# A change to a kernel

A Trainium2 kernel in Tile for eight cores. Each change is traced through the code before it is run; then its result is given, and at the end why.

## The inputs

From the reference program:

~~~python
D_MODEL = 1024
BATCH = 1
SEQ = 256
DEPTH = 2
D_MIX = D_MODEL
D_POOL = D_MIX // 2
D_HGRN = D_MIX - D_POOL
POOL_WINDOWS = (2, 4, 8, 16)
N_POOL_GROUPS = len(POOL_WINDOWS)
POOL_GROUP_DIM = D_POOL // N_POOL_GROUPS
HGRN_HEADS = 4
HGRN_HEAD_DIM = D_HGRN // HGRN_HEADS
CHUNK = 64
D_IN = D_POOL + 4 * D_HGRN
D_FF = ((8 * D_MODEL // 3 + 127) // 128) * 128
ALPHA = (2.0 * DEPTH) ** 0.25
BETA = (8.0 * DEPTH) ** -0.25
LN_EPS = 1e-5
RMS_EPS = 1e-6
kernel_name = "macaron_pool_hgrn2_deepnorm_hybrid"
_drawn_inputs = setup_float32
def setup_float32(seed: int = 0) -> dict:
    key = jax.random.key(0)
    ks = jax.random.split(key, 16)
    nrm = jax.random.normal
    f32 = jnp.float32
    x = nrm(ks[0], (BATCH, SEQ, D_MODEL), f32)
    w_in = nrm(ks[1], (DEPTH, D_MODEL, D_IN), f32) * D_MODEL ** -0.5
    pool_w = nrm(ks[2], (DEPTH, N_POOL_GROUPS, POOL_GROUP_DIM, POOL_GROUP_DIM), f32) * POOL_GROUP_DIM ** -0.5
    pool_scale = 1.0 + 0.02 * nrm(ks[3], (DEPTH, D_POOL), f32)
    lb_param = 0.5 * nrm(ks[4], (DEPTH, D_HGRN), f32)
    hgrn_norm_g = 1.0 + 0.02 * nrm(ks[5], (DEPTH, HGRN_HEAD_DIM), f32)
    w_out = nrm(ks[6], (DEPTH, D_MIX, D_MODEL), f32) * (D_MIX ** -0.5 * BETA)
    ffn1_gate = nrm(ks[7], (DEPTH, D_MODEL, D_FF), f32) * D_MODEL ** -0.5
    ffn1_up = nrm(ks[8], (DEPTH, D_MODEL, D_FF), f32) * D_MODEL ** -0.5
    ffn1_down = nrm(ks[9], (DEPTH, D_FF, D_MODEL), f32) * (D_FF ** -0.5 * BETA)
    ffn2_gate = nrm(ks[10], (DEPTH, D_MODEL, D_FF), f32) * D_MODEL ** -0.5
    ffn2_up = nrm(ks[11], (DEPTH, D_MODEL, D_FF), f32) * D_MODEL ** -0.5
    ffn2_down = nrm(ks[12], (DEPTH, D_FF, D_MODEL), f32) * (D_FF ** -0.5 * BETA)
    ln_g = 1.0 + 0.02 * nrm(ks[13], (DEPTH, 3, D_MODEL), f32)
    ln_b = 0.02 * nrm(ks[14], (DEPTH, 3, D_MODEL), f32)
    return {"x": x, "w_in": w_in, "pool_w": pool_w, "pool_scale": pool_scale, "lb_param": lb_param,
            "hgrn_norm_g": hgrn_norm_g, "w_out": w_out, "ffn1_gate": ffn1_gate, "ffn1_up": ffn1_up,
            "ffn1_down": ffn1_down, "ffn2_gate": ffn2_gate, "ffn2_up": ffn2_up, "ffn2_down": ffn2_down,
            "ln_g": ln_g, "ln_b": ln_b}
def setup_float32(seed=0):
    import zlib
    import numpy as np
    out = dict(_drawn_inputs(seed))
    spreads = {}
    factors = {'pool_scale': 8.0, 'hgrn_norm_g': 8.0}
    for name, (base, spread) in spreads.items():
        noise = np.random.default_rng([zlib.crc32(name.encode()), seed]).standard_normal(out[name].shape)
        drawn = base * np.exp(spread * noise) if base else spread * noise
        out[name] = __import__('jax').numpy.asarray(drawn.astype(out[name].dtype))
    for name, factor in factors.items():
        out[name] = (out[name] * factor).astype(out[name].dtype)
    return out
def setup_inputs():
    return {k: jnp.asarray(v).astype(jnp.bfloat16) for k, v in setup_float32(0).items()}
~~~

## The kernel

This version passes the check below.

~~~python
import ml_dtypes
import numpy as np
from concourse import mybir
import concourse.bass as bass
AF = mybir.ActivationFunctionType
ALU = mybir.AluOpType
BF = mybir.dt.bfloat16
F32 = mybir.dt.float32
I32 = mybir.dt.int32
ET = mybir.EngineType
GROUPS = [list(range(8))]
ALPHA = 4.0 ** 0.25
ALPHA_HI = float(np.float32(ALPHA).astype(ml_dtypes.bfloat16))
ALPHA_LO = ALPHA - ALPHA_HI
LN_EPS = 1e-5
RMS_EPS = 1e-6
FCH = [(0, 128), (128, 128), (256, 96)]
NLEV = 6
DEFER = ((0, 1), (0, 2), (1, 0), (1, 1))
AG_LOADS = {(0, 0, 0): 1.1, (0, 0, 1): 1.5}
def input_shard_spec():
    ax = ("core_a", "core_b", "hbm")
    col = (None, None, ax)
    row = (None, ax, None)
    return {
        "ffn1_gate": col, "ffn1_up": col, "ffn1_down": row,
        "ffn2_gate": col, "ffn2_up": col, "ffn2_down": row,
    }
def _const_table():
    eye = np.eye(128, dtype=np.float32)
    s = np.arange(128)
    a = s[:, None] % 32
    b = np.arange(32)[None, :]
    masks = [(a == b)]
    for l in range(1, NLEV):
        m = 2 ** (l - 1)
        masks.append(((a // m) % 2 == 0) & (b // m == a // m + 1))
    msk = np.stack(masks, 1).astype(np.float32).reshape(128, NLEV * 32)
    blk = (s[:, None] // 32 == np.arange(128)[None, :] // 32).astype(np.float32)
    return np.concatenate(
        [eye, 0.5 * eye, ALPHA_HI * eye, ALPHA_LO * eye,
         np.ones((128, 128), np.float32), np.full((128, 128), 1 / 1024, np.float32), msk, blk], 1).astype(ml_dtypes.bfloat16)
def _stat_table():
    b = np.kron(np.eye(16), np.ones((8, 8))) / 1024
    eps = np.zeros((128, 2))
    eps[:, 1] = LN_EPS
    return np.concatenate([b, eps], 1).astype(np.float32)
def _pool_table():
    out = np.zeros((4, 128, 3, 128), np.float32)
    for g, w in enumerate((2, 4, 8, 16)):
        m = np.zeros((256, 256), np.float32)
        for t in range(256):
            lo = max(0, t - w + 1)
            m[lo:t + 1, t] = 1.0 / min(t + 1, w)
            m[t, t] -= 1.0
        out[g, :, 0] = m[:128, :128]
        out[g, :, 1] = m[128:, 128:]
        out[g, :, 2] = m[:128, 128:]
    return out.reshape(4 * 128, 3 * 128).astype(ml_dtypes.bfloat16)
def kernel(tc, ins, outs):
    nc = tc.nc
    V, A, P, T = nc.vector, nc.scalar, nc.gpsimd, nc.tensor
    pid = nc.partition_id()
    head = pid // 2
    other = pid + 1 - (pid % 2) * 2
    stab = nc.inline_tensor(_stat_table(), name="stab")
    ctab = nc.inline_tensor(_const_table(), name="ctab")
    ptab = nc.inline_tensor(_pool_table(), name="ptab")
    import contextlib
    st = contextlib.ExitStack()
    with st:
        sb = st.enter_context(tc.sbuf_pool(name="sb", bufs=1))
        wk = st.enter_context(tc.sbuf_pool(name="wk", bufs=1))
        ps = st.enter_context(tc.psum_pool(name="ps", bufs=2))
        ps1 = st.enter_context(tc.psum_pool(name="ps1", bufs=1))
        NC = 128 * 7 + NLEV * 32
        cst = sb.tile([128, NC], BF, name="cst")
        eye, half_eye = cst[:, 0:128], cst[:, 128:256]
        alpha_hi, alpha_lo = cst[:, 256:384], cst[:, 384:512]
        ones1 = cst[:, 512:640]
        ones_d = cst[:, 640:768]
        msk = cst[:, 768:768 + NLEV * 32]
        blk = cst[:, 768 + NLEV * 32:NC]
        stt = sb.tile([128, 130], F32, name="stt")
        sumb, epsc = stt[:, 0:128], stt[:, 128:130]
        zero = sb.tile([128, 512], BF, name="zero")
        V.memset(zero[:], 0.0)
        pm = sb.tile([128, 3, 128], BF, name="pm")
        vec = sb.tile([128, 128], BF, name="vec")
        xin = sb.tile([128, 2, 1024], BF, name="xin")
        xv = ins["x"][0].rearrange("(h t) d -> t h d", h=2)
        dummy = sb.tile([128, 8], BF, name="dummy")
        A.activation(dummy[:], zero[:, 0:8], AF.Silu)
        nc.scalar.dma_start(out=cst[:, 0:128], in_=ctab[:, 0:128])
        nc.sync.dma_start(out=xin[:, 0, :], in_=xv[:, 0, :])
        V.memset(vec[:], 0.0)
        nc.scalar.dma_start(out=vec[0:48, :], in_=ins["ln_g"].rearrange("l i (q f) -> (l i q) f", q=8))
        nc.scalar.dma_start(out=vec[48:96, :], in_=ins["ln_b"].rearrange("l i (q f) -> (l i q) f", q=8))
        nc.scalar.dma_start(out=vec[96:98, :], in_=ins["lb_param"][:, bass.ds(head * 128, 128)])
        nc.scalar.dma_start(out=vec[98:100, 0:64], in_=ins["hgrn_norm_g"][:, bass.ds((pid % 2) * 64, 64)])
        nc.scalar.dma_start(out=vec[98:100, 64:128], in_=ins["pool_scale"][:, bass.ds(pid * 64, 64)])
        W, loads = {}, []
        def ld(cost, out, in_, name=""):
            loads.append((cost, out, in_, name))
        def load_ffn(l, f):
            wg = sb.tile([128, 8, 352], BF, name=f"wg{l}{f}")
            wu = sb.tile([128, 8, 352], BF, name=f"wu{l}{f}")
            wd = sb.tile([128, 3, 1024], BF, name=f"wd{l}{f}")
            g = ins[f"ffn{f}_gate"][l].rearrange("(k p) f -> p k f", p=128)
            u = ins[f"ffn{f}_up"][l].rearrange("(k p) f -> p k f", p=128)
            def down():
                d = ins[f"ffn{f}_down"][l]
                for k in range(2):
                    ld(0.8, wd[:, k, :], d[128 * k:128 * k + 128, :], f"wd{l}{f}")
                ld(0.6, wd[0:96, 2, :], d[256:352, :], f"wd{l}{f}")
            if (l, f) in ((0, 2), (1, 1)):
                down()
            step = 4 if (l, f) == (0, 1) else 2
            for k in range(0, 8, step):
                ld(0.27 * step, wg[:, k:k + step, :], g[:, k:k + step, :], f"wg{l}{f}")
            if (l, f) == (0, 1):
                ld(0.8, xin[:, 1, :], xv[:, 1, :])
            for k in range(0, 8, step):
                ld(0.27 * step, wu[:, k:k + step, :], u[:, k:k + step, :], f"wu{l}{f}")
            if (l, f) not in ((0, 2), (1, 1)):
                down()
            W[l, f] = (wg, wu, wd)
        def load_mix(l):
            w = ins["w_in"][l].rearrange("(k p) f -> p k f", p=128)
            wf = sb.tile([128, 8, 128], BF, name=f"wf{l}")
            wq = sb.tile([128, 8, 128], BF, name=f"wq{l}")
            wsg = sb.tile([128, 8, 64], BF, name=f"wsg{l}")
            wvu = sb.tile([128, 8, 256], BF, name=f"wvu{l}")
            wo = sb.tile([128, 1024], BF, name=f"wo{l}")
            pw = sb.tile([128, 64], BF, name=f"pw{l}")
            for t, c in ((wf, 1024), (wq, 512)):
                for a in (0, 4):
                    ld(0.73, t[:, a:a + 4, :], w[:, a:a + 4, bass.ds(head * 128 + c, 128)])
            ld(0.73, wvu[:, :, 0:64], w[:, :, bass.ds(pid * 64 + 1536, 64)])
            ld(0.73, wvu[:, :, 64:128], w[:, :, bass.ds(other * 64 + 1536, 64)])
            ld(0.73, wsg[:], w[:, :, bass.ds(pid * 64 + 2048, 64)])
            for a in (0, 4):
                ld(0.73, wvu[:, a:a + 4, 128:256], w[:, a:a + 4, bass.ds(head * 128, 128)])
            pwv = ins["pool_w"][l].rearrange("g c d -> (g c) d")
            ld(0.1, pw[:], pwv[bass.ds(head * 128, 128), bass.ds((pid % 2) * 64, 64)])
            if l == 0:
                ld(0.3, pm[:], ptab[:, :].rearrange("(g s) (k t) -> g s k t", g=4, k=3)[bass.ds(head, 1)].squeeze(0))
            ld(0.38, wo[0:64, :], ins["w_out"][l][bass.ds(pid * 64 + 512, 64), :])
            ld(0.38, wo[64:128, :], ins["w_out"][l][bass.ds(pid * 64, 64), :])
            W[l, "m"] = (wf, wq, wsg, wvu, wo, pw)
        def after(i, dep):
            tc.add_manual_dep(i.ins, dep.ins.name, mybir.DependencyInfo(
                mybir.DependencyClass.Sync, mybir.DependencyReason.DATA), reason="pace")
        def issue(us, dep=None):
            while loads and us > 0:
                cost, out, in_, _ = loads.pop(0)
                i = nc.sync.dma_start(out=out, in_=in_)
                if dep is not None:
                    after(i, dep)
                us -= cost
        def tick(op):
            issue(mark.get("pace", 0.5), op)
        load_ffn(0, 1)
        issue(100)
        def late_consts():
            nc.scalar.dma_start(out=cst[:, 128:NC], in_=ctab[:, 128:NC])
            nc.scalar.dma_start(out=stt[:], in_=stab[:, :])
        load_mix(0)
        issue(4.3)
        load_ffn(0, 2)
        load_ffn(1, 1)
        at = [i for i, x in enumerate(loads) if x[3] == "wd02"][-1] + 1
        early = [x for x in loads if x[3] == "wd11"]
        loads[:] = loads[:at] + early + [x for x in loads[at:] if x[3] != "wd11"]
        load_mix(1)
        load_ffn(1, 2)
        vecT = sb.tile([128, 128], F32, name="vecT")
        lbt = sb.tile([128, 2], F32, name="lbt")
        lbc = sb.tile([128, 2], F32, name="lbc")
        bTb = sb.tile([128, 48], BF, name="bTb")
        bcen = sb.tile([128, 6, 8], F32, name="bcen")
        k375 = sb.tile([1, 1], F32, name="k375")
        V.memset(k375[:], 0.375)
        gtab = {}
        def setup_vec():
            p = ps1.tile([128, 512], F32, tag="z", name="vps")
            T.matmul(p[:, 0:128], vec[:], eye, start=True, stop=True)
            A.copy(vecT[:], p[:, 0:128])
            A.copy(bTb[:], p[:, 48:96])
            for l, i in DEFER:
                for h in range(2):
                    c0 = (l * 3 + i) * 8
                    P.tensor_copy(bufs["ag", l, i, h][:, 128, :], bTb[:, c0:c0 + 8])
        def setup_late():
            p = ps.tile([128, 512], F32, tag="dn", name="vps", bufs=3)
            b3 = bTb[:].rearrange("p (n q) -> p n q", q=8)
            for q in range(8):
                T.matmul(p[:, 256:262], ones_d, b3[:, :, q], start=(q == 0), stop=(q == 7))
            V.tensor_tensor(bcen[:], vecT[:, 48:96].rearrange("p (n q) -> p n q", q=8),
                            p[:, 256:262].unsqueeze(2).broadcast_to([128, 6, 8]), op=ALU.subtract)
            V.tensor_tensor(lbt[:, 0:1], vecT[:, 97:98], vecT[:, 96:97], op=ALU.subtract)
            A.activation(lbt[:, 1:2], lbt[:, 0:1], AF.Tanh, scale=0.5)
            V.tensor_scalar(lbc[:, 0:1], lbt[:, 1:2], -0.25, 0.25, op0=ALU.mult, op1=ALU.add)
            V.tensor_scalar(lbc[:, 1:2], lbt[:, 1:2], 0.25, 0.75, op0=ALU.mult, op1=ALU.add)
        sels = {}
        def setup_sel(cols):
            for col in cols:
                sels[col] = sb.tile([128, 128], BF, name=f"sel{col}")
                P.tensor_copy(sels[col][:].rearrange("p (t q) -> p t q", q=8), erep(col))
        def setup_tab(cols):
            p = ps1.tile([128, 512], F32, tag="z", name="vps")
            for j, col in enumerate(cols):
                T.matmul(p[:, 128 * j:128 * j + 128], sels[col][:], vec[:], start=True, stop=True)
            t = sb.tile([128, len(cols), 128], BF, name=f"gtab{cols[0]}")
            A.copy(t[:].rearrange("p a b -> p (a b)"), p[:, 0:128 * len(cols)])
            for j, col in enumerate(cols):
                gtab[col] = t[:, j, :]
        def erep(col):
            return eye[:, col:col + 8].unsqueeze(1).broadcast_to([128, 16, 8])
        wm = {}
        for h in range(2):
            for i in range(8):
                n = max(64 >> i, 1)
                t = sb.tile([128, n, 4], F32, name=f"wm{h}_{i}")
                V.memset(t[:], 1.0)
                wm[h, i] = t
        sbig = {}
        for h in range(2):
            t = sb.tile([128, 128], BF, name=f"sbig{h}")
            P.memset(t[:], 0.0)
            sbig[h] = t
        xT, xown = {}, {}
        def load_x(h):
            xT[h] = sb.tile([128, 128, 8], BF, name=f"xT0{h}")
            for q4 in range(2):
                p = ps1.tile([128, 512], F32, tag="z", name="xps") if q4 == 0 else ps.tile([128, 512], F32, tag="dn", name="xps", bufs=3)
                for j in range(4):
                    q = q4 * 4 + j
                    T.matmul(p[:, j * 128:(j + 1) * 128], xin[:, h, q * 128:(q + 1) * 128], eye, start=True, stop=True)
                for j in range(2):
                    q = q4 * 4 + j * 2
                    dst = xT[h][:, :, q:q + 2].rearrange("p t q -> p q t")
                    src = p[:, j * 256:(j + 1) * 256].rearrange("p (q t) -> p q t", q=2)
                    if q4:
                        V.tensor_copy(dst, src)
                    else:
                        A.copy(dst, src)
            xown[h] = sb.tile([128, 128], BF, name=f"xo0{h}")
            P.tensor_copy(xown[h][:], xT[h][:].rearrange("p t q -> p (t q)")[:, bass.ds(pid * 128, 128)])
        def filler(n, w=512):
            warm = ps.tile([128, 512], F32, tag="dn", name="warm", bufs=3)
            for _ in range(n):
                T.matmul(warm[:, 0:w], zero[:, 0:128], zero[:, 0:w], start=True, stop=True)
        sent, mark, late = {}, {}, {}
        def rsqrt(y, v, n, h):
            a = wk.tile([128, 3, n], F32, tag=f"rsa{h}", name="rsa")
            V.tensor_scalar(y.bitcast(I32), v.bitcast(I32), -0.5, float(0x5F3759DF), op0=ALU.mult, op1=ALU.add)
            V.tensor_tensor(a[:, 0, :], y, v, op=ALU.mult)
            V.tensor_tensor(a[:, 1, :], a[:, 0, :], y, op=ALU.mult)
            V.scalar_tensor_tensor(a[:, 2, :], a[:, 1, :], -10.0 / 3, a[:, 1, :], op0=ALU.add, op1=ALU.mult)
            V.scalar_tensor_tensor(y, a[:, 2, :], 5.0, y, op0=ALU.add, op1=ALU.mult)
        def bq(ap):
            return ap.unsqueeze(2).broadcast_to([128, 16, 8])
        cen = []
        def row_mean(w, n, later=False):
            nm = sb.tile([128, 2], F32, name="nm%d" % mark.setdefault("nm", 0))
            mark["nm"] += 1
            rms.extend((w, nm, n, a) for a in range(2))
            if not later:
                row_mean_part(2)
        rms = []
        def row_mean_part(k=1):
            for _ in range(min(k, len(rms))):
                w, nm, n, a = rms.pop(0)
                c = slice(512 * a, 512 * a + 512)
                A.activation(xin[0:n, 0, c], w[:, c], AF.Copy, scale=-1.0 / 1024, accum_out=nm[0:n, a:a + 1])
                if a:
                    cen.append((w, nm[0:n, :]))
        def center(n=9):
            for _ in range(min(n, len(cen))):
                w, nm = cen.pop(0)
                V.tensor_scalar(w, w, nm[:, 0:1], nm[:, 1:2], op0=ALU.add, op1=ALU.add)
        def x1d(cc, k, l, i, h, ident):
            recv = bufs["rv", l, i, h]
            ag = cc.sems[2 * k + 1]
            z = ps1.tile([128, 512], F32, tag="z", name="z")
            T.matmul(z[:, 0:128], alpha_hi, xown[h][:], start=True, stop=False)
            T.matmul(z[:, 0:128], alpha_lo, xown[h][:], start=False, stop=False)
            for r in range(8):
                T.matmul(z[:, 0:128], recv[:, r, :], ident, start=False, stop=(r == 7))
            zz = sb.tile([128, 2, 128], BF, name=f"zz{l}{i}{h}")
            col = (l * 3 + i) * 8
            gb = vecT[:, col:col + 8].unsqueeze(1).broadcast_to([128, 16, 8])
            op = V.tensor_tensor(zz[:, 0, :].rearrange("p (t q) -> p t q", q=8),
                                 z[:, 0:128].rearrange("p (t q) -> p t q", q=8), gb, op=ALU.mult)
            A.activation(zz[:, 1, :], z[:, 0:128], AF.Square)
            xt = bufs["ag", l, i, h]
            inc = cc.remote_dma_broadcast_einops(xt[:, 0:128, :].rearrange("p (r t) q -> p r (t q)", r=8), zz[:, 0, :], remote_sem=ag,
                                                 repeat="R p f -> S p R f")
            cc.wait_inc(ag, inc, acquire=[xt[:, 0:128, :]])
            xT[h] = xt
            issue(AG_LOADS.get((l, i, h), 0), op)
            sent[h] = (z, zz)
        def x2d(cc, k, l, i, h):
            sem = cc.sems[24 + k]
            z, zz = sent[h]
            zz4 = zz[:].rearrange("p a (t q) -> p a t q", q=8)
            sv = z[:, 128:160].rearrange("p (a t) -> p a t", a=2)
            for q in range(8):
                T.matmul(sv, ones_d, zz4[:, :, :, q], start=(q == 0), stop=(q == 7))
            v = wk.tile([128, 16], F32, tag=f"vd{h}", name="vd")
            m1 = wk.tile([128, 16], F32, tag=f"m1{h}", name="m1")
            rr = sb.tile([128, 16], F32, name=f"rr{l}{i}{h}")
            V.tensor_scalar(v[:], z[:, 144:160], LN_EPS, None, op0=ALU.add)
            rsqrt(rr[:], v[:], 16, h)
            rb = bufs["rs", l, i, h]
            inc = cc.remote_dma_broadcast_einops(rb[:, 0:128].rearrange("p (r t) -> p r t", r=8), rr[:], remote_sem=sem,
                                                 repeat="R p f -> S p R f")
            cc.wait_inc(sem, inc, acquire=[rb[:, 0:128]])
            A.copy(m1[:], z[:, 128:144])
            late[h] = (l, i, zz, m1, rr)
        def x3d(h):
            l, i, zz, m1, rr = late.pop(h)
            xo = sb.tile([128, 128], BF, name=f"xo{l}{i}{h}")
            c = wk.tile([128, 16, 8], F32, tag=f"c{h}", name="c")
            c2 = wk.tile([128, 16, 8], F32, tag=f"c2{h}", name="c2")
            P.tensor_tensor(c[:], zz[:, 0, :].rearrange("p (t q) -> p t q", q=8), bq(m1[:]), op=ALU.subtract)
            r2 = wk.tile([128, 16], F32, tag=f"r2{h}", name="r2")
            A.activation(r2[:], rr[:], AF.Copy, scale=0.375)
            P.tensor_tensor(c2[:], c[:], bq(r2[:]), op=ALU.mult)
            P.tensor_tensor(xo[:].rearrange("p (t q) -> p t q", q=8), c2[:],
                            bcen[:, l * 3 + i, :].unsqueeze(1).broadcast_to([128, 16, 8]), op=ALU.add)
            xown[h] = xo
        def send(cc, k, l, i, h, part):
            recv = bufs["rv", l, i, h]
            inc = cc.remote_dma_broadcast_einops(recv[:], part[:], remote_sem=cc.sems[2 * k],
                                                 rearrange="R (S t) (q f) -> S (t q) R f", sizes=dict(S=8, q=8))
            cc.wait_inc(cc.sems[2 * k], inc, acquire=[recv[:]])
        def x1(l, i, h, ident):
            recv = bufs["rv", l, i, h]
            z = ps1.tile([128, 512], F32, tag="z", name="z")
            T.matmul(z[:, 0:128], xown[h][:], alpha_hi, start=True, stop=False)
            T.matmul(z[:, 0:128], xown[h][:], alpha_lo, start=False, stop=False)
            for r in range(8):
                T.matmul(z[:, 0:128], ident, recv[:, r, :], start=False, stop=(r == 7))
            st = wk.tile([128, 2], F32, tag=f"st{h}", name="st")
            jk = wk.tile([128, 128], BF, tag=f"jk{h}", name="jk")
            A.activation(jk[:], z[:, 0:128], AF.Copy, accum_out=st[:, 0:1])
            A.activation(jk[:], z[:, 0:128], AF.Square, accum_out=st[:, 1:2])
            sent[h] = (z, st)
        def x2a(l, i, h):
            z, st = sent[h]
            T.matmul(z[:, 128:130], sumb, st[:], start=True, stop=True)
            mb = wk.tile([128, 2], F32, tag=f"mb{h}", name="mb")
            v = wk.tile([128, 1], F32, tag=f"var{h}", name="var")
            rstd = wk.tile([128, 1], F32, tag=f"rs{h}", name="lnr")
            z3 = wk.tile([128, 128], F32, tag=f"z3{h}", name="z3")
            V.tensor_tensor(mb[:], z[:, 128:130], epsc, op=ALU.add)
            V.scalar_tensor_tensor(v[:], mb[:, 0:1], mb[:, 0:1], mb[:, 1:2], op0=ALU.mult, op1=ALU.subtract, reverse1=True)
            P.tensor_tensor(rstd[:], v[:], mhalf[:], op=ALU.pow)
            col = (l * 3 + i) * 8
            V.scalar_tensor_tensor(z3[:], z[:, 0:128], mb[:, 0:1], gtab[col], op0=ALU.subtract, op1=ALU.mult)
            sent[h] = (z, z3, rstd)
        def x2b(cc, k, l, i, h):
            ag = cc.sems[2 * k + 1]
            s, z3, rstd = sent[h]
            col = 48 + (l * 3 + i) * 8
            xo = sb.tile([128, 128], BF, name=f"xo{l}{i}{h}")
            if l == 1 and i == 2:
                last_op = V.scalar_tensor_tensor(xo[:], z3[:], rstd[:], gtab[col], op0=ALU.mult, op1=ALU.add)
                nat = bufs["ag", l, i, h]
                inc = cc.remote_dma_broadcast_einops(nat[:], xo[:], remote_sem=ag, repeat="R (t q) f -> S (R t) (q f)", sizes=dict(q=8))
                cc.wait_inc(ag, inc, acquire=[nat[:]])
                nc.sync.dma_start(out=outs[0][0, 128 * h:128 * h + 128, :], in_=nat[:])
            else:
                zn = wk.tile([128, 128], BF, tag=f"zn{h}", name="zn")
                V.tensor_scalar(zn[:], z3[:], rstd[:], None, op0=ALU.mult)
                T.matmul(s[:, 256:384], vec[:], erep(col), start=True, stop=False)
                if "mid" in mark:
                    mark.pop("mid")()
                    filler(3)
                T.matmul(s[:, 256:384], zn[:], eye, start=False, stop=True)
                last_op = V.tensor_copy(xo[:], s[:, 256:384])
                xt = bufs["ag", l, i, h]
                inc = cc.remote_dma_broadcast_einops(xt[:].rearrange("p (r t) q -> p r (t q)", r=8), xo[:], remote_sem=ag,
                                                     repeat="R p f -> S p R f")
                cc.wait_inc(ag, inc, acquire=[xt[:]])
                for q in range(8):
                    T.matmul(s[:, 384:400], ones_d, xo[:].rearrange("p (t q) -> p t q", q=8)[:, :, q], start=(q == 0), stop=(q == 7))
                xc = sb.tile([128, 128], BF, name=f"xc{h}")
                V.tensor_tensor(xc[:].rearrange("p (t q) -> p t q", q=8), xo[:].rearrange("p (t q) -> p t q", q=8),
                                bq(s[:, 384:400]), op=ALU.subtract)
                xT[h], xown[h] = xt, xc
            issue(AG_LOADS.get((l, i, h), 0), last_op)
        def evac(part, c, dn, dve=False):
            o = part[:, c * 256:(c + 1) * 256]
            return V.tensor_copy(o, dn[:, 0:256]) if dve else A.copy(o, dn[:, 0:256])
        def ffn(cc, k, l, f, h):
            wg, wu, wd = W[l, f]
            i = 0 if f == 1 else 2
            hT = wk.tile([128, 3, 128], BF, tag=f"hT{h}", name="hT")
            x = xT[h]
            gus = [None] * 3
            def mm(j, a, ks):
                o, n = FCH[j]
                for q in ks:
                    nt = x.shape[1]
                    T.matmul(gus[j][0:n, a, 0:nt] if first else gus[j][a][0:n, 0:nt], (wg, wu)[a][:, q, o:o + n], x[:, :, q], start=(q == 0), stop=(q == 7))
            first = (l, f) == (0, 1)
            if not first:
                bl, bi = (l, 1) if f == 2 else (l - 1, 2)
                rb = bufs["rs", bl, bi, h]
            sgs = {}
            def act(j, a=0):
                n = FCH[j][1]
                sg = wk.tile([128, 128], BF, tag=f"sg{h}{j}", name="sg")
                if first:
                    A.activation(sg[0:n, :], gus[j][0:n, 0, 0:128], AF.Silu)
                    V.tensor_tensor(hT[0:n, j, :], gus[j][0:n, 1, 0:128], sg[0:n, :], op=ALU.mult)
                    return
                if a == 0:
                    gn = wk.tile([128, 129], F32, tag=f"gn{h}{j % 2}", name="gn")
                    V.scalar_tensor_tensor(gn[0:n, :], gus[j][0][0:n, :], 0.375, rb[0:n, :], op0=ALU.mult, op1=ALU.mult)
                    A.activation(sg[0:n, :], gn[0:n, 0:128], AF.Silu, bias=gn[0:n, 128:129])
                    sgs[j] = sg
                else:
                    un = wk.tile([128, 129], F32, tag=f"un{h}{j % 2}", name="un")
                    V.scalar_tensor_tensor(un[0:n, :], gus[j][1][0:n, :], 0.375, rb[0:n, :], op0=ALU.mult, op1=ALU.mult)
                    mark["hT"] = V.scalar_tensor_tensor(hT[0:n, j, :], un[0:n, 0:128], un[0:n, 128:129], sgs[j][0:n, :],
                                               op0=ALU.add, op1=ALU.mult)
                    if j == 1:
                        x3d(h)
            for j in range(3):
                if first:
                    gus[j] = ps.tile([128, 2, 129], F32, tag=("gu", "dn")[h], name="gu", bufs=(4, 3)[h])
                if not first:
                    gus[j] = [ps.tile([128, 129], F32, tag="gu", name="gu", bufs=4) for _ in range(2)]
                    mm(j, 0, range(4))
                    yield
                    mm(j, 0, range(4, 8))
                    act(j, 0)
                    yield
                    mm(j, 1, range(4))
                    yield
                    mm(j, 1, range(4, 8))
                    act(j, 1)
                    tick(mark["hT"])
                    yield
            if first:
                for a in range(2):
                    for ks in (range(0, 4), range(4, 8)):
                        for j in range(3):
                            mm(j, a, ks)
                    if a:
                        for j in range(3):
                            act(j)
                    yield
            part = wk.tile([128, 1024], BF, tag=f"part{h}", name="part")
            dns = {}
            own = first and h == 0
            def down(c, js):
                b = c if own else c // 2
                if b not in dns:
                    dns[b] = ps.tile([128, 258], F32, tag="gu", name="dn", bufs=4) if own else \
                        ps.tile([128, 512], F32, tag="dn", name="dn", bufs=3)
                o = dns[b][:, 0:256] if own else dns[b][:, c % 2 * 256:c % 2 * 256 + 256]
                for j in js:
                    n = FCH[j][1]
                    T.matmul(o, hT[0:n, j, :], wd[0:n, j, c * 256:(c + 1) * 256], start=(j == 0 and (own or c % 2 == 0)), stop=(j == 2 and (own or c % 2 == 1)))
                return o
            def out(c, o):
                t = part[:, c * 256:c * 256 + o.shape[1]]
                return V.tensor_copy(t, o) if c == 0 or own and c == 2 else A.copy(t, o)
            for c in range(4):
                down(c, (0, 1))
            row_mean_part()
            center()
            yield
            for c in (0, 2):
                o = down(c, (2,)), down(c + 1, (2,))
                if own:
                    out(c, o[0])
                    e = out(c + 1, o[1])
                else:
                    e = out(c, dns[c // 2][:])
            send(cc, k, l, i, h, part)
            issue((2.2, 1.6)[h] if first else 0.7, e)
            yield
            if (l, i) in DEFER:
                x1d(cc, k, l, i, h, half_eye)
                yield
                x2d(cc, k, l, i, h)
            else:
                x1(l, i, h, half_eye)
                yield
                x2a(l, i, h)
            yield
            if (l, i) not in DEFER:
                x2b(cc, k, l, i, h)
            yield
        carry = {}
        def mixer_bias(l):
            wf, wq, wsg, wvu, wo, pw = W[l, "m"]
            col = l * 24
            p = ps.tile([128, 512], F32, tag="dn", name="bvp", bufs=3)
            for q in range(8):
                T.matmul(p[:, 0:256], bTb[:, col + q:col + q + 1].broadcast_to([128, 128]), wvu[:, q, :], start=(q == 0), stop=(q == 7))
            bvu = sb.tile([128, 256], BF, name="bvu")
            A.copy(bvu[:], p[:, 0:256])
            return bvu
        def mixer(cc, k, l, h):
            wf, wq, wsg, wvu, wo, pw = W[l, "m"]
            x = xT[h]
            nt = x.shape[1]
            QA = wk.tile([128, 9, 128], BF, tag=f"QA{h}", name="QA")
            KB = wk.tile([128, 8, 128], BF, tag=f"KB{h}", name="KB")
            start = (l, h) == (0, 0)
            fp = ps.tile([128, 2, 129], F32, tag="gu", name="fp", bufs=4)
            for q in range(8):
                T.matmul(fp[:, 0, 0:nt], wf[:, q, :], x[:, :, q], start=(q == 0), stop=(q == 7))
            for q in range(8):
                T.matmul(fp[:, 1, 0:nt], wq[:, q, :], x[:, :, q], start=(q == 0), stop=(q == 7))
            vt = {}
            def vu_mm():
                vt["p"] = vp = ps.tile([128, 512], F32, tag="dn", name="vp", bufs=3)
                for q in range(8):
                    T.matmul(vp[:, 0:256], x[:, 0:128, q], wvu[:, q, :], start=(q == 0), stop=(q == 7))
                if l:
                    T.matmul(vp[:, 256:257], rb[0:1, 0:128], k375[:], start=True, stop=True)
            yield
            th = wk.tile([128, 128], F32, tag=f"th{h}", name="th")
            if l == 0:
                A.activation(th[:], fp[:, 0, 0:128], AF.Tanh, scale=0.5)
                A.activation(QA[:, 0, :], fp[:, 1, 0:128], AF.Copy, scale=128.0 ** -0.5)
            else:
                bm = wk.tile([128, 2], F32, tag=f"bm{h}", name="bm")
                rb = bufs["rs", l, 0, h]
                fn = wk.tile([128, 3, 129], F32, tag=f"fn{h}", name="fn")
                A.activation(bm[:, 0:1], fp[:, 0, 128:129], AF.Copy, scale=0.5)
                A.activation(bm[:, 1:2], fp[:, 1, 128:129], AF.Copy, scale=128.0 ** -0.5)
                V.scalar_tensor_tensor(fn[:, 0, :], fp[:, 0, :], 0.375, rb[:], op0=ALU.mult, op1=ALU.mult)
                A.activation(th[:], fn[:, 0, 0:128], AF.Tanh, scale=0.5, bias=bm[:, 0:1])
                V.scalar_tensor_tensor(fn[:, 1, :], fp[:, 1, :], 0.375, rb[:], op0=ALU.mult, op1=ALU.mult)
                A.activation(QA[:, 0, :], fn[:, 1, 0:128], AF.Identity, scale=128.0 ** -0.5, bias=bm[:, 1:2])
                if h == 0:
                    vu_mm()
            yield
            fg = wm[h, 0][:, :, 1:3]
            th3 = th[:].rearrange("p (n e) -> p n e", e=2)
            kb3 = KB[:, 0, :]
            if l == 0:
                V.tensor_scalar(kb3, th[:], -0.5, 0.5, op0=ALU.mult, op1=ALU.add)
                V.tensor_scalar(fg, th3, 0.5, 0.5, op0=ALU.mult, op1=ALU.add)
            else:
                kf = wk.tile([128, 128], F32, tag=f"kf{h}", name="kf")
                V.tensor_scalar(kf[:], th[:], -1.0, 1.0, op0=ALU.mult, op1=ALU.add)
                V.tensor_scalar(fg, th3, lbc[:, 0:1], lbc[:, 1:2], op0=ALU.mult, op1=ALU.add)
                V.tensor_tensor(kb3, kf[:], lbc[:, 0:1].to_broadcast([128, 128]), op=ALU.mult)
            tick(V.tensor_tensor(QA[:, 1, :].rearrange("p (n e) -> p n e", e=2), QA[:, 0, :].rearrange("p (n e) -> p n e", e=2), fg, op=ALU.mult))
            def levels(lo, hi):
                for i in range(lo, hi):
                    m = 1 << i
                    w = wm[h, i]
                    n = 64 >> i
                    if i < 6:
                        wn = wm[h, i + 1]
                        V.tensor_tensor(wn[:, :, 1:3], w[:, :, 1].rearrange("p (n e) -> p n e", e=2),
                                        w[:, :, 2].rearrange("p (n e) -> p n e", e=2), op=ALU.mult)
                    sh = [128, n, 2, m]
                    def v4(tile, lev):
                        return tile[:, lev, :].rearrange("p (n e m) -> p n e m", e=2, m=m)
                    if i < 6 or h == 1:
                        mark["lv"] = V.tensor_tensor(v4(QA, i + 2), v4(QA, i + 1), w[:, :, 0:2].unsqueeze(3).broadcast_to(sh), op=ALU.mult)
                    if i < 6 or h == 0:
                        P.tensor_tensor(v4(KB, i + 1), v4(KB, i), w[:, :, 2:4].unsqueeze(3).broadcast_to(sh), op=ALU.mult)
            if start:
                mark["mid"] = lambda: levels(0, 1)
                row_mean(wo[:], 128, True)
                for key in ((0, 2), (1, 1)):
                    for j, (_, n) in enumerate(FCH):
                        row_mean(W[key][2][0:n, j, :], n, True)
                row_mean_part(2)
                mark["pace"] = 0.9
            yield
            levels(1 if start else 0, 2)
            tick(mark["lv"])
            row_mean_part()
            if (l, h) == (1, 0):
                row_mean(wo[:], 128)
                W["bvu"] = mixer_bias(l)
            yield
            levels(2, 4)
            tick(mark["lv"])
            yield
            levels(4, 7)
            tick(mark["lv"])
            yield
            if (l, h) != (1, 0):
                vu_mm()
            yield
            vu = wk.tile([128, 256], BF, tag=f"vu{h}", name="vu")
            vp = vt["p"]
            if l == 0:
                A.copy(vu[:], vp[:, 0:256])
            else:
                rc = wk.tile([128, 1], F32, tag=f"rc{h}", name="rc")
                V.tensor_copy(rc[:], vp[:, 256:257])
                V.scalar_tensor_tensor(vu[:], vp[:, 0:256], rc[:], W["bvu"][:], op0=ALU.mult, op1=ALU.add)
            gp = ps.tile([128, 2, 129], F32, tag="gu", name="gp", bufs=4)
            for q in range(8):
                T.matmul(gp[0:64, 0, 0:nt], wsg[:, q, :], x[:, :, q], start=(q == 0), stop=(q == 7))
            sg = wk.tile([128, 128], BF, tag=f"sgm{h}", name="sgm")
            if l == 0:
                A.activation(sg[0:64, :], gp[0:64, 0, 0:128], AF.Silu)
            else:
                V.scalar_tensor_tensor(fn[0:64, 2, :], gp[0:64, 0, :], 0.375, rb[0:64, :], op0=ALU.mult, op1=ALU.mult)
                A.activation(sg[0:64, :], fn[0:64, 2, 0:128], AF.Silu, bias=fn[0:64, 2, 128:129])
            yield
            sp = ps.tile([128, NLEV, 32], F32, tag="dn", name="sp", bufs=3)
            for lv in range(NLEV):
                for b in range(4):
                    c = slice(32 * b, 32 * b + 32)
                    T.matmul(sp[c, lv, :], KB[:, max(lv - 1, 0), c], QA[:, lv, c], start=True, stop=True)
            sm = wk.tile([128, NLEV, 32], BF, tag=f"sm{h}", name="sm")
            V.tensor_tensor(sm[:].rearrange("p l t -> p (l t)"), sp[:].rearrange("p l t -> p (l t)"), msk, op=ALU.mult)
            sd = wk.tile([128, 32], F32, tag=f"sd{h}", name="sd")
            V.tensor_reduce(sd[:], sm[:].rearrange("p l t -> p t l"), axis=mybir.AxisListType.X, op=ALU.add)
            sx = wk.tile([128, 128], BF, tag=f"sx{h}", name="sx")
            sxop = V.tensor_tensor(sx[:].rearrange("p (a t) -> p a t", a=4), sd[:].unsqueeze(1).broadcast_to([128, 4, 32]),
                            blk.rearrange("p (a t) -> p a t", a=4), op=ALU.mult)
            bp = ps.tile([128, 4, 128], F32, tag="dn", name="bp", bufs=3)
            T.matmul(bp[0:32, 0, 32:64], KB[:, 5, 0:32], QA[:, 6, 32:64], start=True, stop=True)
            T.matmul(bp[64:96, 0, 96:128], KB[:, 5, 64:96], QA[:, 6, 96:128], start=True, stop=True)
            T.matmul(bp[0:64, 0, 64:128], KB[:, 6, 0:64], QA[:, 7, 64:128], start=True, stop=True)
            A.copy(sbig[h][0:32, 32:64], bp[0:32, 0, 32:64])
            A.copy(sbig[h][64:96, 96:128], bp[64:96, 0, 96:128])
            A.copy(sbig[h][0:64, 64:128], bp[0:64, 0, 64:128])
            if h == 1:
                T.matmul(bp[:, 1, :], carry["k"], QA[:, 8, :], start=True, stop=True)
                sc = wk.tile([128, 128], BF, tag="sc", name="sc")
                A.copy(sc[:], bp[:, 1, :])
            yield
            pp = ps.tile([128, 2, 129], F32, tag="gu", name="pp", bufs=4)
            T.matmul(pp[:, 0, 0:128], vu[:, 128:256], pm[:, h, :], start=True, stop=(h == 0))
            if h == 1:
                T.matmul(pp[:, 0, 0:128], carry["vu"][:, 128:256], pm[:, 2, :], start=False, stop=True)
            pt = wk.tile([128, 128], BF, tag=f"pt{h}", name="pt")
            A.copy(pt[:], pp[:, 0, 0:128])
            if h == 0:
                filler(2, 256)
            yield
            op = ps.tile([128, 2, 129], F32, tag="gu", name="op", bufs=4)
            T.matmul(op[:, 0, 0:128], vu[:, 0:128], sbig[h][:], start=True, stop=False)
            if h == 1:
                T.matmul(op[:, 0, 0:128], carry["vu"][:, 0:128], sc[:], start=False, stop=False)
            T.matmul(op[:, 0, 0:128], vu[:, 0:128], sx[:], start=False, stop=True)
            if h == 0:
                carry["k"], carry["vu"] = KB[:, 7, :], vu
            T.matmul(pp[64:128, 1, 0:128], pw[:], pt[:], start=True, stop=True)
            yT = wk.tile([128, 128], BF, tag=f"yT{h}", name="yT")
            o2 = wk.tile([128, 128], BF, tag=f"o2{h}", name="o2")
            A.activation(o2[:], op[:, 0, 0:128], AF.Square)
            A.activation(yT[64:128, :], pp[64:128, 1, 0:128], AF.Copy, scale=vecT[64:128, 98 + l:99 + l])
            row_mean_part()
            rs = bp[:].rearrange("p a t -> p (a t)")
            T.matmul(rs[:, 256:257], o2[:], ones1[:, 0:1], start=True, stop=True)
            rv = wk.tile([128, 1], F32, tag=f"rvv{h}", name="rvv")
            V.tensor_scalar(rv[:], rs[:, 256:257], 1.0 / 128, RMS_EPS, op0=ALU.mult, op1=ALU.add)
            rstd = wk.tile([128, 1], F32, tag=f"rstd{h}", name="rstd")
            P.tensor_tensor(rstd[:], rv[:], mhalf[:], op=ALU.pow)
            tick(sxop)
            og = wk.tile([128, 128], BF, tag=f"og{h}", name="og")
            V.scalar_tensor_tensor(og[0:64, :], op[0:64, 0, 0:128], vecT[0:64, 98 + l:99 + l], sg[0:64, :], op0=ALU.mult, op1=ALU.mult)
            center(1)
            yield
            dg = wk.tile([128, 128], BF, tag=f"dg{h}", name="dg")
            V.tensor_tensor(dg[:], eye, rstd[:].to_broadcast([128, 128]), op=ALU.mult)
            T.matmul(rs[0:64, 384:512], ones1[:, 0:64], dg[:], start=True, stop=True)
            V.tensor_tensor(yT[0:64, :], og[0:64, :], rs[0:64, 384:512], op=ALU.mult)
            row_mean_part()
            yield
            if (l, h) == (1, 1):
                x3d(1)
            part = wk.tile([128, 1024], BF, tag=f"part{h}", name="part")
            for c in range(4):
                dn = ps.tile([128, 512], F32, tag="dn", name="dn", bufs=3)
                T.matmul(dn[:, 0:256], yT[:], wo[:, c * 256:(c + 1) * 256], start=True, stop=True)
                e = evac(part, c, dn, c % 2 == 1)
            send(cc, k, l, 1, h, part)
            center(2)
            tick(e)
            row_mean_part()
            if h == 1:
                mark["pace"] = 0.5
            yield
            x1d(cc, k, l, 1, h, eye)
            yield
            x2d(cc, k, l, 1, h)
            yield
            yield
        bufs = {}
        for l, i in DEFER:
            for h in range(2):
                bufs["rs", l, i, h] = sb.tile([128, 129], F32, name=f"rb{l}{i}{h}")
                V.memset(bufs["rs", l, i, h][:, 128:129], 1.0 / 0.375)
        for l in range(2):
            for i in range(3):
                for h in range(2):
                    bufs["rv", l, i, h] = sb.tile([128, 8, 128], BF, name=f"rv{l}{i}{h}")
                    if (l, i) == (1, 2):
                        bufs["ag", l, i, h] = sb.tile([128, 1024], BF, name=f"nat{h}")
                    else:
                        bufs["ag", l, i, h] = sb.tile([128, 129 if (l, i) in DEFER else 128, 8], BF, name=f"xT{l}{i}{h}")
        mhalf = sb.tile([128, 1], F32, name="mhalf")
        V.memset(mhalf[:], -0.5)
        with tc.collective(replica_groups=GROUPS, sems=36, shared_outs=[b[:, 0:128] if b.shape[1] == 129 else b[:] for b in bufs.values()]) as cc, \
                tc.manual_schedule(engines={ET.PE, ET.DVE, ET.Activation, ET.Pool}):
            def go(g, n=1):
                for _ in range(n):
                    next(g)
            def tail(new, old, n=None, skip=0):
                if n is None:
                    go(new, 9 - skip); go(old)
                    go(new, 3); go(old)
                    go(new, 2); go(old)
                else:
                    go(new, n); go(old)
                    go(new, 3); go(old)
                    go(new, 10 - n); go(old)
                    go(new)
            filler(5)
            load_x(0)
            setup_sel((0, 40, 88))
            fa, fb = ffn(cc, 0, 0, 1, 0), ffn(cc, 1, 0, 1, 1)
            go(fa)
            load_x(1)
            late_consts()
            go(fb)
            go(fa)
            setup_vec()
            go(fa, 2)
            setup_tab((0, 40, 88))
            go(fb)
            go(fa)
            go(fb)
            go(fa)
            go(fb)
            go(fa)
            setup_late()
            filler(4)
            for l in range(2):
                if l == 1:
                    fb = ffn(cc, 7, l, 1, 1)
                    tail(fb, fa)
                ma = mixer(cc, 6 * l + 2, l, 0)
                mb = mixer(cc, 6 * l + 3, l, 1)
                seq = "B A A B A B A A A A A" if l == 0 else "A A A A B A A A B A B"
                seq += " b A b b A b A b b b A A" + (" F" if l else "") + " b b b A b A b f b A"
                for c in seq.split():
                    if c == "F":
                        x3d(0)
                    elif c == "f":
                        fa = ffn(cc, 6 * l + 4, l, 2, 0)
                        go(fa)
                    else:
                        go({"A": ma, "B": fb, "b": mb}[c])
                tail(fa, mb, skip=1)
                fb = ffn(cc, 6 * l + 5, l, 2, 1)
                tail(fb, fa, 5 if l else None)
                if l == 0:
                    fa = ffn(cc, 6, 1, 1, 0)
                    tail(fa, fb)
                else:
                    go(fb, 3)
~~~

## The check

Each version is built for the chip and then run in the instruction-level simulator with its race detector on. The run must end, and the outputs must be finite and agree with the reference within bounds. A version can fail by a data race, a semaphore race, a deadlock, NaN or inf, wrong values, a read of memory that it has not written, or a refusal by the build. The simulator fills memory that was never written with NaN and refuses most reads of bytes that still belong to an earlier tile. Tile gives a tile its slot at its first write; tiles of one tag take their slots in the order in which the code first writes them, while other ready work may be reordered; a deadlock over slots is found when the kernel is built.

## Change 1, to the kernel above

~~~diff
--- before.py
+++ after.py
@@ -444,7 +444,8 @@
                     yield
                     mm(j, 1, range(4, 8))
                     act(j, 1)
-                    tick(mark["hT"])
+                    if j < 2:
+                        tick(mark["hT"])
                     yield
             if first:
                 for a in range(2):
@@ -484,7 +485,7 @@
                 else:
                     e = out(c, dns[c // 2][:])
             send(cc, k, l, i, h, part)
-            issue((2.2, 1.6)[h] if first else 0.7, e)
+            issue((2.2, 1.6)[h] if first else 0, e)
             yield
             if (l, i) in DEFER:
                 x1d(cc, k, l, i, h, half_eye)
@@ -586,6 +587,7 @@
             tick(mark["lv"])
             row_mean_part()
             if (l, h) == (1, 0):
+                mark["pace"] = 0.6
                 row_mean(wo[:], 128)
                 W["bvu"] = mixer_bias(l)
             yield
@@ -606,6 +608,9 @@
                 rc = wk.tile([128, 1], F32, tag=f"rc{h}", name="rc")
                 V.tensor_copy(rc[:], vp[:, 256:257])
                 V.scalar_tensor_tensor(vu[:], vp[:, 0:256], rc[:], W["bvu"][:], op0=ALU.mult, op1=ALU.add)
+            if h == 0:
+                center(1)
+                mark["pace"] = 0.5
             gp = ps.tile([128, 2, 129], F32, tag="gu", name="gp", bufs=4)
             for q in range(8):
                 T.matmul(gp[0:64, 0, 0:nt], wsg[:, q, :], x[:, :, q], start=(q == 0), stop=(q == 7))
@@ -671,7 +676,6 @@
             tick(sxop)
             og = wk.tile([128, 128], BF, tag=f"og{h}", name="og")
             V.scalar_tensor_tensor(og[0:64, :], op[0:64, 0, 0:128], vecT[0:64, 98 + l:99 + l], sg[0:64, :], op0=ALU.mult, op1=ALU.mult)
-            center(1)
             yield
             dg = wk.tile([128, 128], BF, tag=f"dg{h}", name="dg")
             V.tensor_tensor(dg[:], eye, rstd[:].to_broadcast([128, 128]), op=ALU.mult)
@@ -688,10 +692,7 @@
                 e = evac(part, c, dn, c % 2 == 1)
             send(cc, k, l, 1, h, part)
             center(2)
-            tick(e)
             row_mean_part()
-            if h == 1:
-                mark["pace"] = 0.5
             yield
             x1d(cc, k, l, 1, h, eye)
             yield
@@ -755,7 +756,7 @@
                 ma = mixer(cc, 6 * l + 2, l, 0)
                 mb = mixer(cc, 6 * l + 3, l, 1)
                 seq = "B A A B A B A A A A A" if l == 0 else "A A A A B A A A B A B"
-                seq += " b A b b A b A b b b A A" + (" F" if l else "") + " b b b A b A b f b A"
+                seq += " b A b b A b A b A b b A" + (" F" if l else "") + " b b b b A b A b f A"
                 for c in seq.split():
                     if c == "F":
                         x3d(0)
~~~

### Trace

1. The diff, hunk by hunk.
 - Hunk 1: in the non-first `ffn`, `tick(mark["hT"])` runs for j = 0, 1 only. It touches the queue `loads` and the Sync-queue weight DMAs.
 - Hunk 2: `issue(... else 0, e)` after `send` in the non-first `ffn`.
 - Hunk 3: `mark["pace"] = 0.6` in step 4 of `mixer` (1,0).
 - Hunk 4: in step 8 with h == 0, for both l, `center(1)` and pace 0.5. It touches `cen`, `wo` and `nm`.
 - Hunk 5: `center(1)` removed from step 11.
 - Hunk 6: `tick(e)` and the h == 1 pace reset removed from step 13.
 - Hunk 7: the order of A, b and f in `seq`. It touches PSUM tags gu (4), dn (3) and z (1).

2. Do the generators still get the same number of calls? A mixer yields 16 times (13 is `send`, 14 `x1d`, 15 `x2d`). For l = 0 the new string has 8 + 5 + 3 = 16 A and 7 + 6 = 13 b, as before. `tail(fa, mb, skip=1)` supplies b14 to b16. No StopIteration arises.

3. Does the new order overfill a PSUM tag? The second part is now b1 A9 b2 b3 A10 b4 A11 b5 A12 b6 b7 A13, and the third is b8 b9 b10 b11 A14 b12 A15 b13 f A16. In dn, A's `bp` lives A9 to A12, and b's `vp` lives b7 to b8, so they no longer overlap. The four `dn` tiles of A13 are evacuated one at a time beside `vp`. In gu, `pp` and `op` of b end in b11, before f writes its first `gu`. In z, A14 and A15 finish before b14 takes the slot. The bank counts hold.

4. Does `f` have its input? `xT[0]` is set by `x1d` in A14, and f follows it. `late[0]` is set in A15, and `x3d(0)` pops it in step 8 of fa for l = 0. Those names exist in time.

5. Is `wo` of layer 0 centred before use? `row_mean_part(2)` in A3 pushes `wo` on `cen`. The new `center(1)` in A8 handles it, and A13 is its first matmul. `wd02` j0 and j1 are finished by b4 and A12 and centred in A13; j2 is finished in b11 and centred in b13. fa reads them in its steps 13 and 14. Centring of these closes.

6. The remaining question is whether the thinner pacing still issues every weight DMA before its first reader in program order. `issue` pops while `us > 0`, so a tick of 0.5 issues one load of 0.54 or 0.73, and a tick of 0.9 issues two. After `issue(4.3)`, six 0.73 loads of mix 0 are out. The queue that remains, numbered:
 - 1 `wsg0`, 2–3 the u columns of `wvu0`, 4 `pw0`, 5 `pm`, 6–7 `wo0`;
 - 8–10 `wd02`, 11–13 `wd11`, 14–17 `wg02`, 18–21 `wu02`, 22–25 `wg11`, 26–29 `wu11`;
 - 30–31 `wf1`, 32–33 `wq1`, 34 `wvu1` columns 0:64, 35 `wvu1` columns 64:128, 36 `wsg1`, 37–38 `wvu1` columns 128:256;
 - 39 `pw1`, 40–41 `wo1`, then the weights of (1,2).

7. The first stretch, unchanged. `issue(2.2)` gives 2.2 − 2.19 = 0.01 left, so items 1–4. `issue(1.6)` gives 5–8. `AG_LOADS` 1.1 gives 9–10. A3 at 0.5 gives 11, then pace becomes 0.9. B7's 1.5 gives 12–14. A4, A5 and A6 give 15–16, 17–18 and 19–20.

8. From here the change acts. A8 now sets pace 0.5 in layer 0 too, since `if h == 0:` has no test on l. One load each follows: b3 21, b4 22, A11 23, b5 24, b6 25, b11 26. The ticks of A13 and b13 are gone. f reads `wg02` (14–17) and its later steps read `wu02` (18–21), which are all out.

9. The ffns. Each non-first `ffn` now issues in steps 4 and 8 only, and `issue(0, e)` issues nothing. fa(0,2): 27, 28. fb(0,2): 29, 30. fa(1,1) reads `wg11` and `wu11`, items 22–29, which are out; it issues 31, 32. fb(1,1) issues 33, 34. `tail(fb, fa)` at l = 1 finishes fb's step 14 before `ma` starts. `AG_LOADS` has only the two layer-0 keys, so the `x1d` calls add nothing.

10. First trip of mixer (1,0). A1 reads `wf1` and `wq1`, items 30–33, all issued. A2 takes the `else` branch: `if h == 0: vu_mm()`. That runs `T.matmul(vp[:, 0:256], x[:, 0:128, q], wvu[:, q, :], ...)` for q = 0..7, over all 256 columns of `wvu1`. Only item 34, columns 0:64, has been issued. Items 35, 37 and 38 come later in the program, as A3's tick is item 35. No earlier statement writes columns 64:256 of `wvu1`, which has its own name in a pool of bufs=1 and no memset.

11. Could those later DMAs be ordered ahead of the matmul? Tile derives dependencies from the access history, so a write recorded after the read must wait for the read. In addition, `issue(..., dep)` ties the load to A3's `QA` operation on the Vector engine, which comes later again. So 192 of the 256 columns are read unwritten on every schedule.

12. Was the old count different? With pace 0.9 the old ticks gave b3 21–22, b4 23–24, A11 25–26, b5 27–28, b6 29–30, A13 31–32, b11 33–34, b13 35–36. fa(0,2) then gave 37, 38 and 39–41 over its three ticks. `wvu1` was complete well before A2. The disagreement comes from hunks 1, 2, 4 and 6 together.

13. Remaining places, briefly. A4 of layer 1 calls `row_mean(wo[:], 128)` and `mixer_bias(l)`, which read `wo1` (40–41) and `wvu1`. A3 issues 35 and A4's tick comes before hunk 3 sets 0.6, so it issues 36. Thus `wo1` is wholly unwritten there, a second read of the same kind. The 0.6 pace arrives too late to help.

14. Weighing. The PSUM order, generator counts and layer-0 centring hold. The certain fault met first is `vu_mm` in A2 of layer 1, reading `wvu1` columns 64:256 before any DMA writes them; the `wo1` read in A4 follows. Since never-written memory holds NaN, the same fault could also be reported as NaN in `vp`. The cause is an unwritten read, so the forecast is that kind of failure.

Verdict before the run: it reads memory that it has not written, or goes out of bounds (chance of passing: 3 in 100).

### Result

The version read memory that it had not written, or went out of bounds.

~~~text
concourse.bass_interp.WorkerFailure: Worker process crashed during simulation: 2 (exit code 1), 4 (exit code 1), 5 (exit code 1), 7 (exit code 1), 8 (exit code 1)
Worker 2 raised RuntimeError: Attempt to read data for sbuf tensor wvu1_162 (id: 31) accessed memory that's partially uninitialized
(The other workers' errors are in this exception's `raised`, and on stderr.)
~~~

## Trying a fix

Step 10 of the trace found this fault, and step 8 its source. `wvu1_162` is `wvu1`, read by `vu_mm` with items 35, 37 and 38 unissued. The repair must issue items through 41 earlier; excluding mixer (0,0) from the reset keeps every thinned tick.

~~~diff
--- before.py
+++ after.py
@@ -611,4 +611,5 @@
             if h == 0:
                 center(1)
+            if not start:
                 mark["pace"] = 0.5
             gp = ps.tile([128, 2, 129], F32, tag="gu", name="gp", bufs=4)
~~~

Pace 0.9 now lasts until b8: b3, b4, A11, b5 and b6 issue items 21 to 30, b11 issues 31, and the four ffns issue 32 to 41. `wvu1` and `wo1` precede their readers. In layer 1 the ticks through b6 issue 42 to 52, before `f`. The centring order and generator counts stay. The remaining risk is a fault in the new order of `seq`, which the first fault hid; the tag counts speak against it. Chance of passing: 88 in 100.

The patched version passed the check.

The run confirms that the weights now arrive before their readers in the simulator; the patched version was not run on a chip. The patch cures the fault. It gives up the pace reset in A8 of layer 0, so 0.9 holds until b8, and the five ticks between the two, b3 to b6 with A11, again issue two loads each. The thinned ticks, the moved `center(1)` and the new `seq` stay, and no run tested those hunks alone. By the recount, 41 items are out before A2, three more than `wvu1` needs and exactly as many as `wo1` needs in A4.

## Why change 1 failed

A weight load exists for a reader only if `issue` popped it earlier in program order. That order comes from the Python code, and here the check refuses the matmul's read of SBUF that nothing has written.

Before change 1, the pace of 0.9 held through layer 0's mixers, which also ticked in step 13. So 36 items were out after them, and the first two ticks of fa(0,2) issued 37 and 38.

A chip would be harmed (not run): by the code, 192 columns have not yet received the weights, and whatever they hold flows into `vu`.

The trace in hindsight. The forecast was right. Steps 9 and 10 decided it, and both hold. Recounting gives 6 loads from `issue(4.3)`, then, in the numbering of step 6, 20 items by A6, 26 by b11, 30 after layer 0's ffns and 34 before A2. Step 12's old schedule also recounts, reaching 41 within fa(0,2).

The result settles step 14's doubt between NaN and a refused read. Step 13's second read, `wo1` in A4, was a real fault in the failing version, but the message does not show it. The patched version lacks it: the second tick of fb(1,1) pays 0.1 and 0.38 from 0.5, leaves 0.02, and so issues 39, 40 and 41 before A2. The run also bears out steps 2 to 4 for the new order, since it passed with that `seq`. Step 5 holds by the code; a pass within bounds alone would not show when a weight is centred.

To carry over. When a change thins out calls that pop a paced load queue, recount the popped items up to the first reader of each tile, because a load emitted after its reader in program order cannot feed it.
